# A change to a kernel

A Trainium2 kernel in Tile for eight cores. Each change is traced through the code before it is run; then its result is given, and at the end why.

## The inputs

From the reference program:

~~~python
D_MODEL = 1024
BATCH = 1
SEQ = 256
DEPTH = 2
GRID_W = 64
CTX_LEN = 256
M_HEADS = 4
M_DQK = 128
M_DV = 256
M_CHUNK = 64
M_QK = M_HEADS * M_DQK
M_V = M_HEADS * M_DV
M_GATES = 2 * 2 * M_HEADS
A_HEADS = 8
A_KV_HEADS = 2
A_GROUP = A_HEADS // A_KV_HEADS
A_HD = 128
A_Q = A_HEADS * A_HD
A_KV = A_KV_HEADS * A_HD
Q_BLOCK = 128
ROPE_THETA = 10000.0
C_WIDTH = D_MODEL
CONV_K = 3
D_FF = 4 * D_MODEL
N_MOD = 6
EPS = 1e-6
COL_SIZES = (M_QK, M_QK, M_V, M_V, M_GATES, A_Q, A_KV, A_KV, C_WIDTH, C_WIDTH, C_WIDTH, D_MODEL, D_MODEL, D_MODEL)
IN_COLS = sum(COL_SIZES)
kernel_name = 'hybrid_mlstm_gqa_shortconv_prefix_block'
_drawn_inputs = setup_float32
def setup_float32(seed: int = 0) -> dict:
    key = jax.random.key(0)
    ks = jax.random.split(key, 24)
    nrm = jax.random.normal
    f32 = jnp.float32
    ib = 0.1 * nrm(ks[8], (DEPTH, 2, 1, M_HEADS), f32)
    fb = 3.0 + jnp.linspace(0.0, 3.0, M_HEADS, dtype=f32)[None, None, None, :] + 0.1 * nrm(ks[9], (DEPTH, 2, 1, M_HEADS), f32)
    return {
        'x': nrm(ks[0], (BATCH, SEQ, D_MODEL), f32),
        'c': nrm(ks[1], (BATCH, D_MODEL), f32),
        'ctx': nrm(ks[2], (BATCH, CTX_LEN, D_MODEL), f32),
        'c_ctx': nrm(ks[3], (D_MODEL,), f32),
        'w_ada': nrm(ks[4], (DEPTH, D_MODEL, N_MOD * D_MODEL), f32) * (0.5 * D_MODEL ** -0.5),
        'b_ada': 0.02 * nrm(ks[5], (DEPTH, N_MOD * D_MODEL), f32),
        'norm1': 1.0 + 0.05 * nrm(ks[6], (DEPTH, D_MODEL), f32),
        'norm2': 1.0 + 0.05 * nrm(ks[7], (DEPTH, D_MODEL), f32),
        'w_in': nrm(ks[10], (DEPTH, D_MODEL, IN_COLS), f32) * D_MODEL ** -0.5,
        'mlstm_gate_b': jnp.concatenate([ib, fb], axis=2),
        'mlstm_norm': 1.0 + 0.05 * nrm(ks[11], (DEPTH, M_V), f32),
        'q_norm': 1.0 + 0.05 * nrm(ks[12], (DEPTH, A_HD), f32),
        'k_norm': 1.0 + 0.05 * nrm(ks[13], (DEPTH, A_HD), f32),
        'conv_w': nrm(ks[14], (DEPTH, CONV_K, C_WIDTH), f32) * CONV_K ** -0.5,
        'w_proj_m': nrm(ks[15], (DEPTH, M_V, D_MODEL), f32) * M_V ** -0.5,
        'w_proj_a': nrm(ks[16], (DEPTH, A_Q, D_MODEL), f32) * A_Q ** -0.5,
        'w_proj_c': nrm(ks[17], (DEPTH, C_WIDTH, D_MODEL), f32) * C_WIDTH ** -0.5,
        'w_out': nrm(ks[18], (DEPTH, D_MODEL, D_MODEL), f32) * D_MODEL ** -0.5,
        'w_up': nrm(ks[19], (DEPTH, D_MODEL, D_FF), f32) * D_MODEL ** -0.5,
        'w_down': nrm(ks[20], (DEPTH, D_FF, D_MODEL), f32) * D_FF ** -0.5,
        'final_norm': 1.0 + 0.05 * nrm(ks[21], (D_MODEL,), f32),
    }
def setup_float32(seed=0):
    import zlib
    import numpy as np
    out = dict(_drawn_inputs(seed))
    spreads = {}
    factors = {'mlstm_norm': 8.0, 'q_norm': 8.0, 'k_norm': 8.0}
    for name, (base, spread) in spreads.items():
        noise = np.random.default_rng([zlib.crc32(name.encode()), seed]).standard_normal(out[name].shape)
        drawn = base * np.exp(spread * noise) if base else spread * noise
        out[name] = __import__('jax').numpy.asarray(drawn.astype(out[name].dtype))
    for name, factor in factors.items():
        out[name] = (out[name] * factor).astype(out[name].dtype)
    return out
def setup_inputs():
    return {k: jnp.asarray(v).astype(jnp.bfloat16) for k, v in setup_float32(0).items()}
~~~

## The kernel

This version passes the check below. Parts that the changes do not touch are left out, as marked.

~~~python
import numpy as np
import concourse.bass as bass
from concourse import mybir
BF = mybir.dt.bfloat16
F32 = mybir.dt.float32
AF = mybir.ActivationFunctionType
OP = mybir.AluOpType
AX = mybir.AxisListType
EPS = 1e-6
COL = dict(mq=0, mk=512, mv=1024, mo=2048, mg=3072, aq=3088, ak=4112, av=4368,
           u=4624, gb=5648, gc=6672, ga=7696, gB=8720, gC=9744)
GROUPS = [list(range(8))]
NEG = -1.0e30
def input_shard_spec():
    return {}
def _tables():
    pos = np.arange(256)
    inv = 10000.0 ** (-np.arange(32, dtype=np.float32) / 32.0)
    ang = np.stack([pos // 64, pos % 64], -1).astype(np.float32)[:, :, None] * inv.astype(np.float32)
    cs, sn = np.cos(ang), np.sin(ang)
    cosf = np.stack([cs, cs], 2).reshape(256, 128)
    sinf = np.stack([-sn, sn], 2).reshape(256, 128)
# ... lines 23 to 35 left out
def kernel(tc, ins, outs):
    K(tc, ins, outs).run()
class K:
    def __init__(self, tc, ins, outs):
        self.tc, self.ins, self.outs, self.nc = tc, ins, outs, tc.nc
        self.last_mm = {}
    def mm(self, out, lhsT, rhs, start, stop, key):
        tc, nc = self.tc, self.nc
        i = nc.tensor.matmul(out, lhsT, rhs, start=start, stop=stop)
        self._chain(i, key)
        return i
    def tr(self, out, in_, ident, key):
        i = self.nc.tensor.transpose(out, in_, ident)
        self._chain(i, key)
        return i
    def _chain(self, i, key):
        k = id(key)
        if k in self.last_mm and not getattr(self, "ordered", False):
            self.tc.add_manual_dep(i.ins, self.last_mm[k][0].ins.name, mybir.DependencyInfo(
                mybir.DependencyClass.NoSync, mybir.DependencyReason.DATA), reason="bank order")
        self.last_mm[k] = (i, key)
    def psum(self, dt=F32):
        self.np_ = getattr(self, "np_", 0) + 1
        n = 512 if dt == F32 else 1024
        return self.pp.tile([128, n], dt, name=f"ps{self.np_}", tag="ps")
    def warm(self, n):
        p = self.psum()
        for _ in range(n):
            self.mm(p[:], self.ones[:], self.ones[:].unsqueeze(1).to_broadcast([128, 4, 128]), True, True, p)
    def sb(self, shape, dt, name, tag=None, bufs=None):
        kw = {}
        if bufs:
            kw["bufs"] = bufs
        return self.pool.tile(shape, dt, name=name, tag=tag or name, **kw)
    def keep(self, shape, dt, name):
        d = self.__dict__.setdefault("kept", {})
        if name not in d:
            d[name] = self.sb(shape, dt, name)
        return d[name]
    def rsqrt(self, ms, name):
        y = self.sb(list(ms.shape), F32, name + "y", tag="nwy", bufs=2)
        self.nc.gpsimd.tensor_scalar(y[:], ms, EPS, None, op0=OP.add)
        self.nc.gpsimd.tensor_tensor(y[:], y[:], self.mhalf[:].to_broadcast(list(ms.shape)), op=OP.pow)
        return y
    def rsqrt_act(self, src, shape, scale, name):
        x = self.sb(shape, F32, name + "l", tag="lnx", bufs=2)
        y = self.sb(shape, F32, name + "e", tag="lny", bufs=2)
        self.nc.scalar.activation(x[:], src, AF.Sqrt, bias=self.eps[:, 0:1], scale=scale)
        self.nc.vector.reciprocal(y[:], x[:])
        return y
    def act_table(self, f, dep=None):
        d = self.sb([128, 1], F32, "tdum", bufs=2)
        self.nc.scalar.activation(d[:], self.eps[:] if dep is None else dep, f, scale=0.0, bias=self.eps[:, 0:1])
    def run(self):
        tc, nc, ins = self.tc, self.nc, self.ins
        self.pid = pid = nc.partition_id()
        self.head = pid // 2
        self.half = pid % 2
        with tc.tile_pool(name="sb", bufs=1) as self.pool, \
                tc.tile_pool(name="w", bufs=1) as self.wp, \
                tc.tile_pool(name="ps", bufs=8, space=bass.MemoryType.PSUM) as self.pp:
            self.body()
    def after(self, inst, dep):
        self.tc.add_manual_dep(inst.ins, dep.ins.name, mybir.DependencyInfo(
            mybir.DependencyClass.Sync, mybir.DependencyReason.DATA), reason="DMA queue order")
    def ld(self, out, in_, gate=None):
        i = self.nc.sync.dma_start(out=out, in_=in_)
        if gate is not None:
            self.after(i, gate)
        return i
    def load_win(self, l, names, gate=None):
        nc, ins, wp, pid = self.nc, self.ins, self.wp, self.pid
        w = ins["w_in"]
        W = self.W
        def src(c0, off, n):
            return w[l, :, bass.ds(off + c0, n)].rearrange("(k p) c -> p k c", p=128)
        for nm in names:
            n = dict(mg=16, mv=256, mo=256, at=384).get(nm, 128)
            W[nm] = wp.tile([128, 8, n], BF, name=f"w{nm}{l}", tag="w" + nm)
# ... lines 115 to 124 left out
    def load_post(self, l, names, gate=None):
        nc, ins, wp, pid = self.nc, self.ins, self.wp, self.pid
        W = self.W
        for nm in names:
            if nm[0] == "p":
                W[nm] = wp.tile([128, 8, 128], BF, name=f"w{nm}{l}", tag="w" + nm)
                src = ins["w_proj_" + nm[1]][l, :, bass.ds(pid * 128, 128)].rearrange("(k p) c -> p k c", p=128)
            elif nm == "out":
                W[nm] = wp.tile([128, 8, 1024], BF, name=f"wout{l}", tag="wout")
# ... lines 134 to 136 left out
            elif nm == "up":
                W[nm] = wp.tile([128, 8, 512], BF, name=f"wup{l}", tag="wup")
                src = ins["w_up"][l, :, bass.ds(pid * 512, 512)].rearrange("(k p) c -> p k c", p=128)
            else:
                W[nm] = wp.tile([128, 4, 1024], BF, name=f"wdown{l}", tag="wdown")
                src = ins["w_down"][l, bass.ds(pid * 512, 512), :].rearrange("(j p) c -> p j c", p=128)
            self.ld(W[nm][:], src, gate)
    def load_ada(self, l, c0, n, parts, gate=None):
        o = 0
        for t in parts:
            m = t.shape[2]
            self.ld(t, self.ins["w_ada"][l, :, bass.ds(self.pid * n + (c0 + o), m)].rearrange("(k p) c -> p k c", p=128), gate)
            o += m
    def mods(self, parts, bias, dst):
        n = sum(t.shape[2] for t in parts) // 128
        pm = self.psum()
# ... lines 153 to 162 left out
    def body(self):
        tc, nc, ins, pid = self.tc, self.nc, self.ins, self.pid
        sb, psum = self.sb, self.psum
        from concourse.masks import make_identity
        q, g = nc.sync, nc.gpsimd
        self.W = {}
        ENG = mybir.EngineType
# ... lines 170 to 172 left out
        adaA = self.wp.tile([128, 8, 256], BF, name="adaA", tag="wmo")
# ... lines 174 to 181 left out
        self.modB0 = sb([128, 8, 4, 2], F32, "modB0")
# ... lines 183 to 193 left out
        with tc.manual_schedule(engines={ENG.PE, ENG.Activation, ENG.DVE, ENG.SP, ENG.Pool}):
# ... lines 195 to 208 left out
            with tc.collective(replica_groups=GROUPS, shared_outs=[self.modA[:]], sems=1) as cc:
# ... lines 210 to 233 left out
                for i in range(4):
                    s, j = divmod(i, 2)
                    if j == 0:
                        jk = sb([128, 1024], BF, "jk", tag="xo")
                        nc.scalar.activation(jk[:], xin[s][:, j, :], AF.Square, accum_out=hs[:, i:i + 1])
                    else:
# ... lines 240 to 246 left out
                D = sb([128, 2, 4, 128], BF, "D", tag="GS")
# ... lines 248 to 255 left out
            for k in range(8):
# ... lines 257 to 260 left out
                px.append(p)
            self.load_win(0, ("mg", "mk"), mA)
            self.load_win(0, ("mq", "mv"))
            q.dma_start(out=rows[16:20, :], in_=ins["b_ada"][0, bass.ds(pid * 512 + 2048, 512)].rearrange("(k p) -> k p", p=128))
            q.dma_start(out=rows[20:26, :], in_=ins["b_ada"][1, bass.ds(pid * 768, 768)].rearrange("(k p) -> k p", p=128))
            q.dma_start(out=rows[26:34, :], in_=ins["norm1"][1].rearrange("(k p) -> k p", p=128))
            self.load_win(0, ("at", "u"))
            q.dma_start(out=rows[34:50, :], in_=ins["norm2"][:, :].rearrange("l (k p) -> (l k) p", p=128))
            q.dma_start(out=rows[50:58, :], in_=ins["final_norm"][:].rearrange("(k p) -> k p", p=128))
            q.dma_start(out=rows[58:64, :], in_=ins["conv_w"][:, :, bass.ds(pid * 128, 128)].rearrange("l k p -> (l k) p"))
            self.load_win(0, ("gc", "gb", "mo"))
            q.dma_start(out=mgain_b[:], in_=ins["mlstm_norm"][:, bass.ds(self.head * 256, 256)].partition_broadcast(128))
            q.dma_start(out=xrow[0:32, :], in_=ins["x"][0, bass.ds(pid * 32, 32), :])
            q.dma_start(out=xrow[32:64, :], in_=ins["ctx"][0, bass.ds(pid * 32, 32), :])
            self.load_win(0, ("gC", "gB", "ga"))
        self.sel = sb([128, 2], F32, "sel")
# ... lines 277 to 288 left out
        G = sb([128, 8, 2], F32, "G00")
        nc.vector.scalar_tensor_tensor(G[:], sc1, 1.0, colA[:, 8:16].unsqueeze(2).to_broadcast([128, 8, 2]), op0=OP.add, op1=OP.mult)
        sh = self.modcol(0, 0)
        B0 = {}
        for s in range(2):
            B0["xn1_%d" % s] = sb([128, 8, 256], BF, f"xn1_{s}_0", tag=f"X{s}")
        for k in range(8):
            nc.scalar.activation(B0["xn1_1"][:, k, :], px[k][:, 256:512], AF.Identity, bias=sh[:, k, 1:2], scale=G[:, k, 1:2])
            nc.vector.tensor_scalar(B0["xn1_0"][:, k, :], px[k][:, 0:256], G[:, k, 0:1], sh[:, k, 0:1], op0=OP.mult, op1=OP.add)
        self.gb = sb([128, 2], F32, "gb")
        self.ngb = sb([128, 2], F32, "ngb")
# ... lines 300 to 303 left out
        def late_setup():
            pt2 = psum(BF)
            self.tr(pt2[:, 0:128], rows[:], ident[:], pt2)
            self.cols = cols = sb([128, 128], F32, "cols")
            nc.vector.tensor_copy(cols[:, 18:28], pt2[:, 16:26])
            nc.vector.tensor_copy(cols[:, 36:44], pt2[:, 26:34])
            nc.vector.tensor_copy(cols[:, 44:74], pt2[:, 34:64])
            pxt = psum(BF)
            for k in range(8):
                self.tr(pxt[:, k * 64:(k + 1) * 64], xrow[:, k * 128:(k + 1) * 128], ident[0:64, 0:64], pxt)
            self.xres = [sb([128, 8, 32], F32, f"xres{s}") for s in range(2)]
            for s in range(2):
                nc.vector.tensor_copy(self.xres[s][:], pxt[:, 0:512].rearrange("p (k s t) -> p k s t", k=8, s=2)[:, :, s, :])
        self.late_setup = late_setup
        with tc.manual_schedule(engines={ENG.PE, ENG.Pool}):
            self.ordered = True
            for nm in ("yc", "ya", "ym"):
                B0[nm] = sb([128, 8, 512], BF, f"{nm}0", tag=nm)
            adaB = self.wp.tile([128, 8, 512], BF, name="adaB", tag="wup")
            self.load_ada(0, 2048, 512, [adaB[:]])
            with tc.collective(replica_groups=GROUPS, shared_outs=[B0[nm][:] for nm in ("yc", "ya", "ym")] + [self.modB0[:]], sems=4) as cc:
                self.cc, self.sem_i = cc, 0
                W1 = {}
                def swap(f):
                    W0, self.W = self.W, W1
                    f()
                    self.W = W0
                def late():
                    late_setup()
                    self.load_post(0, ("out",), self.last_tm)
                def modb0():
                    self.mods([adaB[:]], self.cols[:, 18:22], self.modB0)
                    self.make_G(0, 1)
                    self.load_post(0, ("up",))
                    swap(lambda: self.load_win(1, ("u", "gc")))
                self.load_post(0, ("pc", "pa", "pm"))
                for _ in self.mixers(0, B0, {"late": late, "mod": modb0}):
                    pass
        with tc.manual_schedule(engines={ENG.PE, ENG.Pool, ENG.DVE, ENG.Activation}):
            B0.update(C0 := self.ybufs(0))
            B1 = {"xn1_%d" % s: sb([128, 8, 256], BF, f"xn1_{s}_1", tag=f"X{s}") for s in range(2)}
            with tc.collective(replica_groups=GROUPS, shared_outs=[t[:] for t in C0.values()] + [t[:] for t in B1.values()] + [self.modB1[:]], sems=11) as cc:
                self.cc, self.sem_i = cc, 0
                self.act_table(AF.Sqrt, self.th[:, 2, 0:1])
                shift_rows, s1, s2, sq2, stat2, up, down, fin = self.post(0, B0)
                xn = [None, None]
                th = self.last_th
                s1()
                swap(lambda: self.load_win(1, ("at",), (th, th, self.last_mb)))
                shift_rows(0)
                s2(0)
# ... lines 355 to 362 left out
                ada1 = [self.wp.tile([128, 8, c], BF, name=f"ada1{t}", tag=t) for t, c in (("wmo", 256), ("wgC", 128), ("wgB", 128), ("wga", 128), ("wmq", 128))]
                parts = [t[:] for t in ada1]
                self.load_ada(1, 0, 768, parts, self.last_r2)
                up(0, (1,))
                self.gains(1)
                up(1, (0,))
                down(0)
                swap(lambda: self.load_win(1, ("gb",), self.last_snd))
                up(1, (1,))
                self.mods(parts, self.cols[:, 22:28], self.modB1)
                swap(lambda: self.load_win(1, ("mg", "mk"), self.last))
                self.W, Wp = W1, self.W
                self.load_post(1, ("pc",), self.last)
# ... lines 376 to 379 left out
                def n0():
                    self.norm_ag(0, xn[0], 1, 0, 32, B1["xn1_0"])
                down(1, {1: n0})
                self.warm(3)
                swap(lambda: self.load_win(1, ("mq", "mv", "mo"), self.last_snd))
                swap(lambda: self.load_post(1, ("pa",), self.last_snd))
                def ctx():
                    xn[1] = fin(1)
                    self.norm_ag_a(1, xn[1], 1, 0, 32)
                def ctx2():
                    self.norm_ag_b(1, 1, 0, 32, B1["xn1_1"])
                    g.tensor_copy(self.spad[:, :, 0:65:64], self.modcol(1, 3))
# ... lines 392 to 394 left out
                next(l1)
            for nm in ("yc", "ya", "ym"):
                B1[nm] = sb([128, 8, 256], BF, f"{nm}1", tag=nm)
            with tc.collective(replica_groups=GROUPS, shared_outs=[B1[nm][:] for nm in ("yc", "ya", "ym")], sems=3) as cc:
                self.cc, self.sem_i = cc, 0
                next(l1, None)
            B1.update(C1 := self.ybufs(1))
            with tc.collective(replica_groups=GROUPS, shared_outs=[t[:] for t in C1.values()], sems=8) as cc:
                self.cc, self.sem_i = cc, 0
                self.act_table(AF.Sqrt, self.th[:, 2, 0:1])
                shift_rows, s1, s2, sq2, stat2, up, down, fin = self.post(1, B1)
# ... lines 406 to 415 left out
                for s in range(2):
                    xf[s] = fin(s)
            fin = [sb([128, 8, 128], BF, f"fin{s}", tag=("yc", "ya")[s]) for s in range(2)]
            rr = [sb([128, 8, 16], F32, f"rr{s}") for s in range(2)]
            with tc.collective(replica_groups=GROUPS, shared_outs=[f[:] for f in fin + rr], sems=4) as cc:
                self.cc, self.sem_i = cc, 0
                for s in range(2):
                    xb = sb([128, 8, 16], BF, "fxb", tag="nxb32", bufs=2)
# ... lines 424 to 434 left out
                            self.mm(pr[:, 0:1], rr[s][0:1].rearrange("p r t -> p (r t)"), self.onef[0:1, :], True, True, pr)
                    rc = sb([128, 1], F32, "rc", bufs=2)
                    nc.vector.tensor_copy(rc[:], pr[:, 0:1])
                    fs = sb([128, 1024], BF, f"fs{s}", tag=f"X{s}")
                    nc.scalar.activation(fs[:, 0:384], pf[0][:, 0:384], AF.Copy, scale=rc[:])
                    nc.vector.tensor_scalar(fs[:, 384:1024], pf[1][:, 0:640], rc[:], None, op0=OP.mult)
                    ov = self.outs[0][0, :, :].rearrange("(r q t) f -> q r t f", r=8, q=2, t=16)
                    nc.sync.dma_start(out=ov[s], in_=fs[:])
    def ybufs(self, l):
        sb = self.sb
        T = 256 if l == 0 else 128
        B = {}
        for s in range(2):
            B["ma%d" % s] = sb([128, 8, T // 8], BF, f"ma{s}_{l}", tag=f"ma{s}")
            B["sr%d" % s] = sb([128, 8, T // 8], BF, f"sr{s}_{l}", tag=f"sr{s}")
            B["xn2_%d" % s] = sb([128, 8, T], BF, f"xn2_{s}_{l}", tag=("P", "rSI")[s])
            B["rb%d" % s] = sb([128, 8, 8, T // 8], BF, f"rb{s}_{l}", tag=("xo", "rQ")[s])
        return B
    def bcast(self, dst, src, pat, kind="repeat"):
        return self.bcast_ap(dst[:], dst, src, pat, kind)
    def bcast_ap(self, dst_ap, dst, src, pat, kind="repeat"):
        cc = self.cc
        s = cc.sems[self.sem_i]
        self.sem_i += 1
        inc = cc.remote_dma_broadcast_einops(dst_ap, src, remote_sem=s, **{kind: pat})
        cc.wait_inc(s, inc, acquire=[dst_ap])
    def modcol(self, l, j):
        if l == 0 and j < 2:
            t, o = self.modA, j * 8
        elif l == 0:
            t, o = self.modB0, (j - 2) * 8
        else:
            t, o = self.modB1, j * 8
        return t[:].rearrange("p r u s -> p (r u) s")[:, o:o + 8, :]
    def make_G(self, l, which):
        j = 0 if which == 0 else 3
        g0 = (28 if which == 0 else 44) + l * 8
        G = self.sb([128, 8, 2], F32, f"G{l}{which}")
        gc = self.cols[:, g0:g0 + 8].unsqueeze(2).to_broadcast([128, 8, 2])
        if l == 0:
            self.nc.vector.scalar_tensor_tensor(G[:], self.modcol(l, j + 1), 1.0, gc, op0=OP.add, op1=OP.mult)
        else:
            self.nc.gpsimd.tensor_scalar(G[:], self.modcol(l, j + 1), 1.0, None, op0=OP.add)
            self.nc.gpsimd.tensor_tensor(G[:], G[:], gc, op=OP.mult)
        self.G[l, which] = G
    def square(self, x, t):
        sq = self.sb([128, 8, 32], BF, "sq", bufs=2)
        self.nc.scalar.activation(sq[:, :, 0:t], x[:], AF.Square)
        return sq
    def sumsq(self, sq, t):
        ps = self.psum()
        for k in range(8):
            self.mm(ps[:, 0:t], self.ones[:], sq[:, k, 0:t], k == 0, k == 7, ps)
        return ps
    def stat(self, x, t):
        return self.rsqrt_act(self.sumsq(self.square(x, t), t)[:, 0:t], [128, t], 1.0 / 1024, "st")
    def norm_ag(self, s, x, l, which, t, dst, ms=None):
        self.norm_ag_a(s, x, l, which, t)
        self.norm_ag_b(s, l, which, t, dst)
    def norm_ag_a(self, s, x, l, which, t):
        xg = self.sb([128, 8, 32], F32, "nxg", tag="mg0", bufs=2)
        self.nc.gpsimd.tensor_tensor(xg[:, :, 0:t], x[:], self.G[l, which][:, :, s:s + 1].to_broadcast([128, 8, t]), op=OP.mult)
        self.ng = xg, self.square(x, t)
    def norm_ag_b(self, ms, l, which, t, dst):
        nc, sb = self.nc, self.sb
        bc = lambda ap: ap[:, :, ms:ms + 1].to_broadcast([128, 8, t])
        xg, sq = self.ng
        r = self.rsqrt_act(self.sumsq(sq, t)[:, 0:t], [128, t], 1.0 / 1024, "st")
        nc.vector.tensor_tensor(xg[:, :, 0:t], xg[:, :, 0:t], r[:].unsqueeze(1).to_broadcast([128, 8, t]), op=OP.mult)
        xb = sb([128, 8, t], BF, "nxb", tag=f"nxb{t}", bufs=2)
        self.last_xn = nc.vector.tensor_tensor(xb[:], xg[:, :, 0:t], bc(self.modcol(l, 0 if which == 0 else 3)), op=OP.add)
        self.bcast_ap(dst[:].rearrange("p k (r t) -> p k r t", r=8), dst, xb[:], "R p k t -> S p k R t")
    def gains(self, l):
        sb, g = self.sb, self.nc.gpsimd
        self.GC = GC = sb([128, 2, 2, 128], F32, "GC")
        self.GS = GS = sb([128, 2, 2, 128], F32, "GS")
        qg = self.qkg[:, l, :, :]
        for i in range(2):
            g.tensor_tensor(GC[:, i], self.rope[:, i, 0, :].unsqueeze(1).to_broadcast([128, 2, 128]), qg, op=OP.mult)
        qgv = qg.rearrange("p j (a h f) -> p (j a) h f", a=2, h=2)
        for i in range(2):
            for h in range(2):
                sv = self.rope[:, i, 1, :].rearrange("p (a h f) -> p a h f", a=2, h=2)[:, :, h, :]
                for j in range(2):
                    g.tensor_tensor(GS[:, i, j].rearrange("p (a h f) -> p a h f", a=2, h=2)[:, :, h, :], sv, qgv[:, 2 * j:2 * j + 2, 1 - h, :], op=OP.mult)
    def mixers(self, l, B, hooks):
        nc, tc, sb, psum, W, mm = self.nc, self.tc, self.sb, self.psum, self.W, self.mm
        full = l == 0
        ns = 2 if full else 1
        n = ns * 256
        xl, xc = B["xn1_0"], B["xn1_1"]
        seg = (xc, xl)
        v, a_, g = nc.vector, nc.scalar, nc.gpsimd
        v2 = lambda ap: ap.rearrange("p (s t) -> p s t", s=2)
        st = {}
        xo = sb([128, 8, 2, 128], BF, f"xo{l}", tag="xo")
        SI = sb([128, 2, 512], F32, f"rSI{l}", tag="rSI")
        SP, IT = SI[:, 0, :], SI[:, 1, :]
        kT = sb([128, 512], BF, "kT")
        qT = sb([128, 2, 128], BF, "qT")
        VA = self.keep([128, 4, 257], BF, "VA")
        wgx = self.keep([128, 8, 128], BF, "wgx")
        ssq = sb([128, 8], F32, "ssq")
        if l == 0:
            v.memset(wgx[:], 0.0)
            g.memset(VA[:, :, 256:257], 1.0)
        g.memset(SI[:], 0.0)
        if not full:
            g.memset(ssq[:], 1.0)
        def own():
            self.last_xo = v.tensor_copy(xo[:, :, 0, :], xl[:, :, bass.ds(self.half * 128, 128)])
            if full:
                v.tensor_copy(xo[:, :, 1, :], xc[:, :, bass.ds(self.half * 128, 128)])
        def gate_w():
            wv = W["mg"][:].rearrange("p k (d t h) -> p k t d h", d=2, t=2)
            v.tensor_copy(wgx[:].rearrange("p k (t d m) -> p k t d m", t=2, d=2)[:, :, :, :, 0:1], wv[:, :, :, :, bass.ds(self.head, 1)])
        def gates(i):
            pg = st["pg", i] = psum()
            for k in range(8):
                mm(pg[:, 0:256], wgx[:, k, :], seg[i][:, k, :], k == 0, k == 7, pg)
        def gates_f(*segs):
            for i in segs:
                pg, o = st["pg", i], i * 256
                self.last_sp = a_.activation(SP[0:1, o:o + 256], pg[64:65, 0:256], AF.Softplus, bias=self.ngb[64:65, l:l + 1], scale=-1.0)
                a_.activation(SP[32:33, o:o + 256], pg[96:97, 0:256][:, ::-1], AF.Softplus, bias=self.ngb[96:97, l:l + 1], scale=-1.0)
        def gates_i(*segs):
            for i in segs:
                pg, o = st["pg", i], i * 256
                a_.activation(IT[0:1, o:o + 256], pg[0:1, 0:256], AF.Identity, bias=self.gb[0:1, l:l + 1])
                a_.activation(IT[32:33, o:o + 256], pg[32:33, 0:256][:, ::-1], AF.Identity, bias=self.gb[32:33, l:l + 1])
        def chain():
            self.act_table(AF.Exp, SP[:, 0:1])
            with tc.high_priority():
                NB = sb([128, 512], F32, "rNB")
                v.tensor_tensor_scan(NB[:], self.onef[:].to_broadcast([128, 512]), SP[:], 0.0, op0=OP.mult, op1=OP.add)
                A = sb([128, 512], F32, "rA")
                v.tensor_tensor(A[:], IT[:], NB[:], op=OP.add)
            Q = sb([128, 2, 512], F32, f"rQ{l}", tag="rQ")
            with tc.high_priority():
                TA = self.TA
                a_.copy(TA[0:1, :], A[0:1, :])
                a_.copy(v2(TA[32:33, :]), v2(A[32:33, :])[:, :, ::-1])
                g.tensor_tensor(TA[64:65, :], A[0:1, :], TA[0:1, :], op=OP.subtract)
                g.tensor_tensor(v2(TA[96:97, :]), v2(A[32:33, :])[:, :, ::-1], v2(TA[32:33, :]), op=OP.subtract)
                v.tensor_tensor_scan(Q[:, 0, :], A[:], A[:], 0.0, op0=OP.max, op1=OP.max)
            OWN = self.keep([128, 2, 2, 128], F32, "rOWN")
            if l == 0:
                g.memset(OWN[:], 0.0)
            def pick(e, q):
                q4 = Q[:, q, :].rearrange("p (s t) -> p s t", s=2)
                e.tensor_copy(OWN[0:1, q], q4[0:1, :, bass.ds(self.half * 128, 128)])
                e.tensor_copy(OWN[32:33, q, :, ::-1], q4[32:33, :, bass.ds((1 - self.half) * 128, 128)])
            with tc.high_priority():
                pick(v, 0)
                tm = self.TM[:].rearrange("p s t -> p (s t)")
                ow = OWN[:, 0].rearrange("p s t -> p (s t)")
                v.tensor_copy(tm[0:33, :], ow[0:33, :])
                self.last_tm = v.tensor_tensor(tm[64:97, :], ow[0:33, :], tm[0:33, :], op=OP.subtract)
            v.tensor_tensor(Q[:, 1, :], NB[:], Q[:, 0, :], op=OP.subtract)
            pick(v, 1)
            st.update(OWN=OWN)
        def split_rows(c0):
            A, TA, c1 = st["A"], self.TA, c0 + 256
            a_.copy(TA[0:1, c0:c1], A[0:1, c0:c1])
            self.last_ta = a_.copy(TA[32:33, c0:c1], A[32:33, c0:c1][:, ::-1])
            g.tensor_tensor(TA[64:65, c0:c1], A[0:1, c0:c1], TA[0:1, c0:c1], op=OP.subtract)
            g.tensor_tensor(TA[96:97, c0:c1], A[32:33, c0:c1][:, ::-1], TA[32:33, c0:c1], op=OP.subtract)
        def chain_lat():
            NB = st["NB"] = sb([128, 512], F32, "rNB")
            A = st["A"] = sb([128, 512], F32, "rA")
            Q = sb([128, 2, 512], F32, "rQ1", tag="rQ")
            OWN = st["OWN"] = self.keep([128, 2, 2, 128], F32, "rOWN")
# ... lines 607 to 610 left out
            for q, src in ((0, Q[:, 0, 256:512]), (1, NB[:, 256:512])):
                v.tensor_copy(OWN[0:1, q, 1, :], src[0:1, bass.ds(self.half * 128, 128)])
                v.tensor_copy(OWN[32:33, q, 1, ::-1], src[32:33, bass.ds((1 - self.half) * 128, 128)])
            split_rows(256)
        def chain_ctx():
            NB, A, OWN = st["NB"], st["A"], st["OWN"]
            r = slice(0, 33)
            mc = sb([128, 2], F32, "mc")
            v.tensor_tensor_scan(NB[r, 0:256], self.onef[r].to_broadcast([33, 256]), SP[r, 0:256], 0.0, op0=OP.mult, op1=OP.add)
            v.tensor_scalar(mc[r, 1:2], NB[r, 255:256], -1.0, None, op0=OP.mult)
            v.scalar_tensor_tensor(A[r, 0:256], NB[r, 0:256], NB[r, 255:256], IT[r, 0:256], op0=OP.subtract, op1=OP.add)
            v.tensor_reduce(mc[r, 0:1], A[r, 0:256], axis=AX.X, op=OP.max)
            split_rows(0)
            v.tensor_scalar(OWN[r, 0, 1, :], OWN[r, 0, 1, :], mc[r, 0:1], mc[r, 1:2], op0=OP.max, op1=OP.max)
            v.tensor_copy(self.TM[r, 1, :], OWN[r, 0, 1, :])
            self.last_tm = v.tensor_tensor(self.TM[64:97, 1, :], OWN[r, 0, 1, :], self.TM[r, 1, :], op=OP.subtract)
            v.tensor_tensor(OWN[r, 1, 1, :], OWN[r, 1, 1, :], OWN[r, 0, 1, :], op=OP.subtract)
        def mk(i):
            pk = psum()
            for k in range(8):
                mm(pk[:, 0:256], W["mk"][:, k, :], seg[i][:, k, :], k == 0, k == 7, pk)
            a_.copy(kT[:, i * 256:(i + 1) * 256], pk[:, 0:256])
        def mq():
            pq = psum()
            for k in range(8):
                mm(pq[:, 0:128 * ns], W["mq"][:, k, :], xo[:, k, 0:ns, :], k == 0, k == 7, pq)
            a_.activation(qT[:, 0:ns, :], pq[:, 0:128 * ns].rearrange("p (s t) -> p s t", t=128), AF.Copy, scale=128.0 ** -0.5)
        def mv(i):
            pv = psum()
            for j in range(2):
                for k in range(8):
                    mm(pv[:, j * 256:(j + 1) * 256], seg[i][:, k, j * 128:(j + 1) * 128], W["mv"][:, k, :], k == 0, k == 7, pv)
            a_.copy(VA[:, 2 * i:2 * i + 2, 0:256], pv[:].rearrange("p (j c) -> p j c", j=2))
        QK = sb([128, 4, 2, 128], BF, "QK")
        vA = sb([128, 4, 128], BF, "vA")
        qkT = sb([128, 2, 4, 128], BF, "qkT")
        def at(s):
            at_mm(s)
            at_sq(s)
            at_va(s)
            at_r(s)
            at_xn(s)
        def at_mm(s, js=(0, 1)):
            c0 = 0 if (full or s == 0) else 128
            pa = st.setdefault(("at", s), ([], c0))[0]
            for j in js:
                p = psum()
                for k in range(8):
                    mm(p[:, c0:384], (xl, xc)[s][:, k, j * 128:(j + 1) * 128], W["at"][:, k, c0:384], k == 0, k == 7, p)
                pa.append(p)
        def at_sq(s, js=(0, 1)):
            pa, c0 = st["at", s]
            junk = sb([128, 128], F32, "junk")
            for j in js:
                i, p = 2 * s + j, pa[j]
                if c0 == 0:
                    a_.activation(junk[:], p[:, 0:128], AF.Square, scale=128.0 ** -0.5, accum_out=ssq[:, 2 * i:2 * i + 1])
                a_.activation(junk[:], p[:, 128:256], AF.Square, scale=128.0 ** -0.5, accum_out=ssq[:, 2 * i + 1:2 * i + 2])
        def at_r(s):
            h = st["at", s][1] // 128
            st["ra", s] = self.rsqrt(ssq[:, 4 * s + h:4 * s + 4:1 + h], "ra")
        def at_va(s):
            for j in range(2):
                a_.copy(vA[:, 2 * s + j, :], st["at", s][0][j][:, 256:384])
        def at_xn(s):
            pa, c0 = st["at", s]
            ra = st["ra", s]
            qg = self.qkg[:, l, :, :]
            if s == 0:
                XN = st["XN"] = sb([128, 2, 2, 128], F32, "XN")
# ... lines 681 to 687 left out
        def rope():
            XN = st["XN"]
            XA = sb([128, 2, 2, 128], F32, "XA")
            XB = sb([128, 2, 2, 128], F32, "XB")
            f = lambda ap: ap.rearrange("p a b (x h f) -> p (a b x) h f", x=2, h=2)
            g.tensor_tensor(f(XB[:])[:, :, 0, :], f(XN[:])[:, :, 1, :], f(self.GS[:])[:, :, 0, :], op=OP.mult)
            v.tensor_tensor(XA[:], XN[:], self.GC[:], op=OP.mult)
            v.tensor_tensor(f(XB[:])[:, :, 1, :], f(XN[:])[:, :, 0, :], f(self.GS[:])[:, :, 1, :], op=OP.mult)
            v.tensor_tensor(QK[:, 0:2], XA[:], XB[:], op=OP.add)
        def at_t():
            pt = psum(BF)
            for i in range(4):
                for j in range(2):
                    if j == 0 and not full and i >= 2:
                        continue
                    self.tr(pt[:, (j * 4 + i) * 128:(j * 4 + i + 1) * 128], QK[:, i, j, :], self.ident[:], pt)
            nq = 4 if full else 2
            v.tensor_copy(qkT[:, 0, 0:nq, :], pt[:, 0:128 * nq].rearrange("p (i t) -> p i t", t=128))
            a_.copy(qkT[:, 1], pt[:, 512:1024].rearrange("p (i t) -> p i t", t=128))
        def conv_mm(mid=None):
            pgc, pu, pgb = psum(), psum(), psum()
            sv2 = lambda p: p[:, 0:n].rearrange("p (s t) -> p s t", t=256)
            gcs = sb([128, 2, 256], F32, "gcs")
            for nm, p in (("gc", pgc), ("u", pu), ("gb", pgb)):
                if mid and nm == "gb":
                    mid()
                for i in range(ns):
                    for k in range(8):
                        mm(p[:, i * 256:(i + 1) * 256], W[nm][:, k, :], (xl, xc)[i][:, k, :], k == 0, k == 7, p)
                if nm == "gc":
                    a_.copy(gcs[:, 0:ns, :], sv2(pgc))
            cu = self.keep([128, 2, 258], F32, "cu")
            if l == 0:
                g.memset(cu[:], 0.0)
            v.tensor_tensor(cu[:, 0:ns, 1:257], sv2(pu), gcs[:, 0:ns, :], op=OP.mult)
            if mid:
                hooks["ctx2"]()
            cw = lambda kk: self.cols[:, 68 + 3 * l + kk:69 + 3 * l + kk]
            ct = sb([128, 2, 256], F32, "ctmp")
            a_.activation(ct[:, 0:ns, :], cu[:, 0:ns, 1:257], AF.Copy, scale=cw(1))
            v.scalar_tensor_tensor(ct[:, 0:ns, :], cu[:, 0:ns, 0:256], cw(0), ct[:, 0:ns, :], op0=OP.mult, op1=OP.add)
            v.scalar_tensor_tensor(ct[:, 0:ns, :], cu[:, 0:ns, 2:258], cw(2), ct[:, 0:ns, :], op0=OP.mult, op1=OP.add)
            yc = sb([128, 512], BF, "yc_s")
            v.tensor_tensor(yc[:, 0:n].rearrange("p (s t) -> p s t", t=256), ct[:, 0:ns, :], sv2(pgb), op=OP.mult)
            st["yc"] = yc
        def conv_out():
            self.bcast(B["yc"], st["yc"][:, 0:n], "R p f -> S p R f")
        sc = 128.0 ** -0.5
        P = sb([128, 4, 512], BF, f"P{l}", tag="P")
        mx = sb([128, 4], F32, "mx")
        den = sb([128, 4], F32, "den")
        def scores(*tiles):
            scores_a(*tiles)
            scores_b(*tiles)
# ... lines 742 to 756 left out
        def scores_b(*tiles):
            for i in tiles:
                pv_, nk = sp[i]
                v.reciprocal(den[:, i:i + 1], den[:, i:i + 1])
                v.tensor_scalar(P[:, i, 0:nk], P[:, i, 0:nk], den[:, i:i + 1], None, op0=OP.mult)
        PT = sb([128, 4, 256], BF, "PT")
# ... lines 763 to 777 left out
        def pv_mm():
            py = psum()
            for kt in range(4):
                mm(py[:, 0:256], vA[:, kt, :], PT[:, kt, :], kt == 0, kt == 3, py)
            if full:
                for kt in range(2):
                    mm(py[:, 256:512], vA[:, 2 + kt, :], PTc[:, kt, :], kt == 0, kt == 1, py)
            ya = sb([128, 512], BF, "ya_s")
            a_.copy(ya[:, 0:n], py[:, 0:n])
            self.bcast(B["ya"], ya[:, 0:n], "R p f -> S p R f")
        og = sb([128, 2, 256], F32, "og")
        def mo():
            po = psum()
            for i in range(ns):
                for k in range(8):
                    mm(po[:, i * 256:(i + 1) * 256], xo[:, k, i, :], W["mo"][:, k, :], k == 0, k == 7, po)
            a_.activation(og[:, 0:ns, :], po[:, 0:n].rearrange("p (s t) -> p s t", t=256), AF.Tanh, scale=0.5)
            g.tensor_scalar(og[:, 0:ns, :], og[:, 0:ns, :], 0.5, 0.5, op0=OP.mult, op1=OP.add)
            g.tensor_tensor(og[:, 0:ns, :], og[:, 0:ns, :], self.mgain[:, l:l + 1, :].to_broadcast([128, ns, 256]), op=OP.mult)
        flo = sb([128, 2, 2], F32, "flo")
        def columns():
            pc = psum()
            OWN = st["OWN"]
            for i in range(ns):
                mm(pc[:, i * 2:i * 2 + 2], OWN[:, 1, 1 - i, :], self.sel[:], True, True, pc)
            a_.activation(flo[:, :, 0:ns], pc[:, 0:2 * ns].rearrange("p (s d) -> p d s", d=2), AF.Exp)
        def s_mm():
            pS = psum()
            if full:
                pS2 = psum()
                mm(pS[:, 0:256], kT[:, 0:128], qT[:, ::-1, :], True, True, pS)
                mm(pS[:, 256:512], kT[:, 128:256], qT[:], True, True, pS)
                mm(pS2[:, 0:128], kT[:, 256:384], qT[:, 0, :], True, True, pS2)
                mm(pS2[:, 128:256], kT[:, 384:512], qT[:, 0, :], True, True, pS2)
                st["S"] = ((pS, 512), (pS2, 256))
            else:
                for i in range(4):
                    mm(pS[:, i * 128:(i + 1) * 128], kT[:, i * 128:(i + 1) * 128], qT[:, 0, :], True, True, pS)
                st["S"] = ((pS, 512),)
        E = [sb([128, 768], BF, f"E{d}") for d in range(2)]
        def weights(d, prod=True):
            TA, TM = self.TA, self.TM
            on = self.nsel[:, d, :]
            pR = psum()
            def blk(p, c0, w, i):
                mm(p[:, c0:c0 + w], TA[:, i * 128:(i + 1) * 128], self.selb[:, d:d + 1].to_broadcast([128, w]), False, False, p)
            if full:
                mm(pR[:, 0:256], on, TM[:], True, False, pR)
                blk(pR, 0, 256, 0)
                mm(pR[:, 0:128], self.ident[:], self.mask[:, d, 0, :], False, True, pR)
                mm(pR[:, 256:512], on, TM[:, ::-1, :], True, False, pR)
                blk(pR, 256, 256, 1)
                mm(pR[:, 384:512], self.ident[:], self.mask[:, d, 1, :], False, True, pR)
                pR2 = psum()
                mm(pR2[:, 0:256], on, TM[:, 1:2, :].to_broadcast([128, 2, 128]), True, False, pR2)
                blk(pR2, 0, 128, 2)
                blk(pR2, 128, 128, 3)
                mm(pR2[:, 0:256], self.ident[:], self.mask[:, d, :, :], False, True, pR2)
                R = (pR, pR2)
            else:
                mm(pR[:], on, TM[:, 1:2, :].to_broadcast([128, 4, 128]), True, False, pR)
                for i in range(4):
                    blk(pR, i * 128, 128, i)
                mm(pR[:, 256:512], self.ident[:], self.mask[:, d, :, :], False, True, pR)
                R = (pR,)
            c = 0
            for (S, w), p in zip(st["S"], R):
                a_.activation(E[d][:, c:c + w], p[:, 0:w], AF.Exp)
                c += w
            if prod:
                weighted(d)
        def weighted(d):
            c = 0
            for S, w in st["S"]:
                v.tensor_tensor(E[d][:, c:c + w], S[:, 0:w], E[d][:, c:c + w], op=OP.mult)
                c += w
        dn = sb([128, 2, 2], F32, "dn")
        HM = sb([128, 2, 256], F32, "HM")
        hs = sb([128, 2], F32, "hs")
        YM = sb([128, 2, 256], BF, "YM")
        num = {}
        def num_mm(d, s):
            p = psum()
            if s == 0:
                bl = ((128, 0), (256, 1), (512, 2), (640, 3)) if full else ((0, 0), (128, 1), (256, 2), (384, 3))
            else:
                bl = ((0, 0), (384, 1))
            for b, (c0, i) in enumerate(bl):
                mm(p[:, 0:257], E[d][:, c0:c0 + 128], VA[:, i, :], b == 0, b == len(bl) - 1, p)
            num[d, s] = p
        def combine():
# ... lines 869 to 885 left out
        def combine_y():
            rh = st["rh"]
            for s in range(ns):
                v.scalar_tensor_tensor(YM[:, s, :], HM[:, s, :], rh[:, s:s + 1], og[:, s, :], op0=OP.mult, op1=OP.mult)
        def ym_out():
            pt = psum(BF)
            for s in range(ns):
                for dv in range(2):
                    c0 = (dv * ns + s) * 128
                    self.tr(pt[:, c0:c0 + 128], YM[:, s, dv * 128:(dv + 1) * 128], self.ident[:], pt)
            yms = sb([128, 512], BF, "ym_s")
            self.last_ym = a_.copy(yms[:, 0:n], pt[:, 0:n])
            self.bcast(B["ym"], yms[:, 0:n], "R p f -> S p R f")
        self.th = sb([128, 3, 512], F32, "th")
        def branch(b):
            nm = ("gC", "gB", "ga")[b]
            p = psum()
            for i in range(ns):
                for k in range(8):
                    mm(p[:, i * 256:(i + 1) * 256], W[nm][:, k, :], (xl, xc)[i][:, k, :], k == 0, k == 7, p)
            self.last_th = a_.activation(self.th[:, b, 0:n], p[:, 0:n], AF.Tanh, scale=0.5)
        hook = lambda nm: hooks.get(nm, lambda: None)()
        if full:
            gate_w()
            gates(0), gates(1)
            gates_f(0, 1)
            gates_i(0, 1)
            own()
            chain()
            self.gains(0)
            mk(0), mk(1), mq()
            mv(0), mv(1)
            at(0)
            rope()
            s_mm(), weights(0), weights(1), columns()
            at(1)
            hook("late")
            conv_mm(), conv_out()
            hook("mod")
            at_t()
            num_mm(0, 0), num_mm(1, 0)
            num_mm(0, 1), num_mm(1, 1)
            scores(0, 1)
            mo()
            scores(2, 3)
            combine()
            combine_y()
            branch(0)
            p_t()
            pv_mm()
            ym_out()
            branch(1)
            branch(2)
        else:
            own()
            gate_w()
            conv_mm(hooks["ctx"])
# ... lines 943 to 945 left out
            gates_i(1)
            mk(1)
            mq()
            chain_lat()
            at_mm(0, (0,))
# ... lines 951 to 968 left out
            at_va(1)
            mk(0)
            mv(1)
            at_xn(0)
            rope()
            at_xn(1)
            s_mm()
            weights(0, False), weights(1, False)
            weighted(0)
            at_t()
            mv(0)
            weighted(1)
            columns()
            scores_a(0, 1)
            num_mm(0, 0), num_mm(1, 0)
# ... lines 984 to 994 left out
    def post(self, l, B):
        nc, sb, psum, W, mm = self.nc, self.sb, self.psum, self.W, self.mm
        v, a_, g = nc.vector, nc.scalar, nc.gpsimd
        full = l == 0
        T = 256 if full else 128
        t = T // 8
        def cols(ap, s):
            if full:
                return ap[:, s * 256:(s + 1) * 256]
            return ap.rearrange("p (r q t) -> p r q t", r=8, q=2)[:, :, s, :]
        def ymk(s, h, dv):
            if full:
                y = B["ym"][:].rearrange("p r (v s t) -> p r v s t", v=2, s=2)
                return y[:, 2 * h:2 * h + 2, dv, s, :]
            y = B["ym"][:].rearrange("p r (v a q t) -> p r v a q t", v=2, a=4, q=2)
            return y[:, 2 * h:2 * h + 2, dv, :, s, :]
# ... lines 1011 to 1041 left out
        def prep(gate):
            i = g.tensor_tensor(gG[:], self.modcol(l, 2), self.G[l, 1][:], op=OP.mult)
            self.after(i, gate)
            if full:
                g.tensor_copy(spad[:, :, 0:65:64], self.modcol(l, 3))
            for s in range(2):
                xG[s] = sb([128, 8, t], F32, f"xG{s}", tag=("rNB", "rA")[s])
                g.tensor_tensor(xG[s][:], xold(s), bc(self.G[l, 1][:], s), op=OP.mult)
        def shift_rows(h):
            p = psum()
            for k in range(8):
                mm(p[0:65, 0:256], spad[:, k, :], W["up"][:, k, h * 256:(h + 1) * 256], k == 0, k == 7, p)
            a_.copy(brow[0:65, h * 256:(h + 1) * 256], p[0:65, 0:256])
        def stage1():
            proj(0, 0)
            proj(1, 0)
            if not full:
                shift_rows(0)
            proj(0, 1)
            prep(self.last_mg)
            proj(1, 1)
            if not full:
                shift_rows(1)
            proj(0, 2)
            proj(1, 2)
# ... lines 1067 to 1082 left out
        def sq2(s):
            sqs[s] = self.square(newx[s], t)
        def stat2(s):
            ps = self.sumsq(sqs[s], t)
            sr = sb([128, t], BF, "srow", bufs=2)
            a_.activation(sr[:], ps[:, 0:t], AF.Sqrt, bias=self.eps[:, 0:1], scale=1.0 / 1024)
            self.bcast(B["sr%d" % s], sr[:], "R p t -> S p R t")
            y = sb([128, t], F32, "r2", bufs=2)
            v.tensor_scalar(y[:], ps[:, 0:t], 1.0 / 1024, EPS, op0=OP.mult, op1=OP.add)
            self.last_r2 = v.reciprocal(y[:], y[:])
            gr[s] = grt[:, s]
            g.tensor_tensor(gr[s], y[:].unsqueeze(1).to_broadcast([128, 8, t]), bc(self.modcol(l, 5), s), op=OP.mult)
        hh = {}
        def up(s, half=(0, 1)):
            if 0 in half:
                hh[s] = sb([128, 4, 256], BF, f"hh{s}", tag=("XA", "XB")[s])
# ... lines 1099 to 1112 left out
        def down(s, mid=None):
            self.partial(s, lambda ct: [(W["down"][:, j, ct * 128:(ct + 1) * 128], hh[s][:, j, 0:T]) for j in range(4)], B["rb%d" % s], T, mid)
        def fin(s):
            p = psum()
            r = B["rb%d" % s]
            for k in range(8):
                mm(p[:, 0:T], self.ident[:], r[:, k].rearrange("p c t -> p (c t)"), k == 0, k == 7, p)
            xn = sb([128, 8, t], F32, f"xf{s}_{l}", tag=f"xres{s}")
            v.tensor_tensor(xn[:], p[:, 0:T].rearrange("p (c t) -> p c t", c=8), gr[s], op=OP.mult)
            v.tensor_tensor(xn[:], xn[:], newx[s][:], op=OP.add)
            return xn
        return shift_rows, stage1, stage2, sq2, stat2, up, down, fin
    def partial(self, s, f, dst, T, mid=None):
        nc, sb, psum, mm = self.nc, self.sb, self.psum, self.mm
# ... lines 1127 to 1141 left out
~~~

## The check

Each version is built for the chip and then run in the instruction-level simulator with its race detector on. The run must end, and the outputs must be finite and agree with the reference within bounds. A version can fail by a data race, a semaphore race, a deadlock, NaN or inf, wrong values, a read of memory that it has not written, or a refusal by the build. The simulator fills memory that was never written with NaN and refuses most reads of bytes that still belong to an earlier tile. Tile gives a tile its slot at its first write; tiles of one tag take their slots in the order in which the code first writes them, while other ready work may be reordered; a deadlock over slots is found when the kernel is built.

## Change 1, to the kernel above

~~~diff
--- before.py
+++ after.py
@@ -1,6 +1,7 @@
 import numpy as np
 import concourse.bass as bass
 from concourse import mybir
+from concourse.replica_groups import get_cc_xor_peer_info
 BF = mybir.dt.bfloat16
 F32 = mybir.dt.float32
 AF = mybir.ActivationFunctionType
@@ -319,9 +320,11 @@
             self.ordered = True
             for nm in ("yc", "ya", "ym"):
                 B0[nm] = sb([128, 8, 512], BF, f"{nm}0", tag=nm)
+            kT = self.keep([128, 512], BF, "kT")
+            VA = self.keep([128, 4, 257], BF, "VA")
             adaB = self.wp.tile([128, 8, 512], BF, name="adaB", tag="wup")
             self.load_ada(0, 2048, 512, [adaB[:]])
-            with tc.collective(replica_groups=GROUPS, shared_outs=[B0[nm][:] for nm in ("yc", "ya", "ym")] + [self.modB0[:]], sems=4) as cc:
+            with tc.collective(replica_groups=GROUPS, shared_outs=[B0[nm][:] for nm in ("yc", "ya", "ym")] + [self.modB0[:], kT[:], VA[:]], sems=5) as cc:
                 self.cc, self.sem_i = cc, 0
                 W1 = {}
                 def swap(f):
@@ -450,6 +453,23 @@
             B["xn2_%d" % s] = sb([128, 8, T], BF, f"xn2_{s}_{l}", tag=("P", "rSI")[s])
             B["rb%d" % s] = sb([128, 8, 8, T // 8], BF, f"rb{s}_{l}", tag=("xo", "rQ")[s])
         return B
+    def pair_send(self, parts, acquire):
+        cc = self.cc
+        sem = cc.sems[self.sem_i]
+        self.sem_i += 1
+        inc = 0
+        for arm in self.tc.SwitchCoreId([mybir.EngineType.Pool], n=256):
+            to = get_cc_xor_peer_info(arm.logical, 1, node_id_4=arm.node_id_4)
+            aps = parts(arm.logical % 2)
+            eng = [e for e in range(16) if to.peer_dma_mask >> e & 1]
+            width = [ap.shape[-1] for ap in aps]
+            cut = [len(eng) * sum(width[:i]) // sum(width) for i in range(len(aps) + 1)]
+            cc.remote_dma_fused([bass.RemoteDMATransfer(
+                dma_engine_mask=sum(1 << e for e in eng[cut[i]:cut[i + 1]]), srcs=[ap],
+                dsts=[bass.Dst(ap, rid=to.peer_routing_id, pnc=to.peer_pid, write_sem=sem.sem)],
+                alu_op=bass.HOSTGEN_ALU_COPY) for i, ap in enumerate(aps)])
+            inc = len(eng)
+        cc.wait_inc(sem, inc, acquire=acquire)
     def bcast(self, dst, src, pat, kind="repeat"):
         return self.bcast_ap(dst[:], dst, src, pat, kind)
     def bcast_ap(self, dst_ap, dst, src, pat, kind="repeat"):
@@ -530,7 +550,7 @@
         xo = sb([128, 8, 2, 128], BF, f"xo{l}", tag="xo")
         SI = sb([128, 2, 512], F32, f"rSI{l}", tag="rSI")
         SP, IT = SI[:, 0, :], SI[:, 1, :]
-        kT = sb([128, 512], BF, "kT")
+        kT = self.keep([128, 512], BF, "kT")
         qT = sb([128, 2, 128], BF, "qT")
         VA = self.keep([128, 4, 257], BF, "VA")
         wgx = self.keep([128, 8, 128], BF, "wgx")
@@ -630,6 +650,23 @@
             for k in range(8):
                 mm(pk[:, 0:256], W["mk"][:, k, :], seg[i][:, k, :], k == 0, k == 7, pk)
             a_.copy(kT[:, i * 256:(i + 1) * 256], pk[:, 0:256])
+        kT4 = kT[:].rearrange("p (s h t) -> p s h t", s=2, h=2)
+        VA4 = VA[:].rearrange("p (s h) c -> p s h c", s=2)
+        def kv_own(*ii):
+            n2 = len(ii)
+            s0 = 1 - ii[-1]
+            pk, pv = psum(), psum()
+            xi = xo[:, :, ii[0]:ii[-1] + 1, :][:, :, ::-1, :] if n2 == 2 else xo[:, :, ii[0]:ii[0] + 1, :]
+            for k in range(8):
+                mm(pk[:, 0:128 * n2], W["mk"][:, k, :], xi[:, k], k == 0, k == 7, pk)
+            for j, i in enumerate(ii[::-1]):
+                for k in range(8):
+                    mm(pv[:, j * 256:(j + 1) * 256], xo[:, k, i, :], W["mv"][:, k, :], k == 0, k == 7, pv)
+            a_.copy(kT[:].rearrange("p (s c) -> p s c", s=2)[:, s0:s0 + n2, bass.ds(self.half * 128, 128)], pk[:, 0:128 * n2].rearrange("p (s t) -> p s t", t=128))
+            a_.copy(VA4[:, s0:s0 + n2, bass.ds(self.half, 1), 0:256],
+                    pv[:, 0:256 * n2].rearrange("p (s h c) -> p s h c", h=1, c=256))
+        def kv_send():
+            self.pair_send(lambda h: [kT4[:, s, h, :] for s in range(2)] + [VA4[:, s, h, :] for s in range(2)], [kT[:], VA[:]])
         def mq():
             pq = psum()
             for k in range(8):
@@ -913,14 +950,15 @@
             own()
             chain()
             self.gains(0)
-            mk(0), mk(1), mq()
-            mv(0), mv(1)
+            kv_own(0, 1)
+            mq()
+            kv_send()
             at(0)
             rope()
-            s_mm(), weights(0), weights(1), columns()
             at(1)
             hook("late")
             conv_mm(), conv_out()
+            s_mm(), weights(0), weights(1), columns()
             hook("mod")
             at_t()
             num_mm(0, 0), num_mm(1, 0)
~~~

### Trace

1. The diff, hunk by hunk.
   - Import: `get_cc_xor_peer_info`, used only in `pair_send`.
   - Collective in `body`: `kT` ([128, 512] bf16) and `VA` ([128, 4, 257] bf16) are created with `keep` before the collective and added to `shared_outs`; `sems` goes from 4 to 5.
   - `pair_send`: a switch on Pool over core ids, one fused remote DMA per arm, and one `cc.wait_inc`.
   - `mixers`: `kT` becomes a kept tile, so layer 1 reuses it.
   - `kv_own` and `kv_send`: two PSUM tiles from tag `ps`, copies into the core's own half, then a send to the peer.
   - Call order in layer 0: `mk`, `mv` replaced by `kv_own(0, 1)`, `mq()`, `kv_send()`; `s_mm` to `columns` moved behind `conv_out()`.

2. Semaphores of the layer-0 collective. `kv_send` takes `cc.sems[0]`, and `conv_out` takes 1 through `bcast_ap`. The `modB0` exchange is in the left-out part of `mods`; the old total of 4 covered it with `yc`, `ya` and `ym`. One more gives 5. Each use advances `sem_i`, and `pair_send` advances it once outside the arm loop, so no index is reused. The count closes.

3. Do the halves carry the right keys? `seg = (xc, xl)`, so context is segment 0. With `ii = (0, 1)`, `n2 = 2` and `s0 = 1 - 1 = 0`. `xo` index 0 is `xl` and 1 is `xc`; `[:, :, ::-1, :]` puts `xc` first, so `pk[:, 0:128]` is context and `pk[:, 128:256]` is latent. For half 1 the copy goes to kT columns 128:256 and 384:512, which are tiles 1 and 3. For half 0 they are 0:128 and 256:384. This agrees with `s_mm`.
   For values, `ii[::-1]` gives i = 1 at j = 0 (`pv` columns 0:256), then i = 0 (256:512). The destination `VA4[:, 0:2, half, 0:256]` is VA tile 2s + half, and the source view is [128, 2, 1, 256], the same shape. The indices close.

4. PSUM in `kv_own`. `pk` uses 256 fp32 columns of one bank and `pv` uses 512, exactly 2 KiB. In `pv` the group j = 1 starts after j = 0 has ended. The Trainium skill says a starting matmul clears bits and not data, so columns 0:256 keep their finished sums. ScalarE reads PSUM and writes SBUF, which is legal. No fault.

5. The send. `parts(arm.logical % 2)` gives [128, 128] twice and [128, 257] twice, with source and destination the same AP. Widths sum to 770. With 16 engines, the cuts are 0, 16*128//770 = 2, 4096//770 = 5, 8208//770 = 10, 16: shares of 2, 3, 5 and 6 engines. With 8 engines they are 0, 1, 2, 5, 8; with 4 they are 0, 0, 1, 2, 4, whose first mask would be empty. The real mask is not printed. `inc = len(eng)` is that of the last arm; it assumes one increment per engine and equal counts in all arms. This stays open, and no failure follows from it.

6. Who writes the remotely received bytes? On core 0, its peer core 1 writes `VA4[:, s, 1, :]`, tiles 1 and 3, all 257 columns, column 256 included. Core 0's own `a_.copy` writes `VA4[:, 0:2, 0, 0:256]`, tiles 0 and 2: disjoint. The kT halves are likewise disjoint.
   But core 0 also executes `g.memset(VA[:, :, 256:257], 1.0)` for l == 0. That covers column 256 of all four tiles, including tiles 1 and 3. The same bytes receive core 1's DMA.

7. Does something order that memset before the peer's write? The memset is inside `self.mixers(0, ...)`, called after `with tc.collective(..., shared_outs=[..., kT[:], VA[:]])` is entered. The collective announces that the shared outputs may be written; in the printed order nothing touching VA stands before that point, so the announcement has no memset to wait for.
   Core 1's send waits for its own `kv_own` copies and its own column memset, which it reads as source. Those are core 1's instructions and say nothing of core 0's Pool. The earlier exchange of `modA` precedes the memset on both cores, so it does not order it either.

8. Could the receiver's wait order it? `cc.wait_inc(sem, inc, acquire=acquire)` orders later accesses on core 0 behind the arrival of the DMA. The memset is an earlier access on core 0; no edge runs from its completion to core 1's issue. Core 0's own outgoing send does follow the memset, but core 1 does not wait for it before sending. The two writes are therefore unordered, though both store 1.0 and the memset will usually be long finished. Equal values do not supply an order. If the builder delayed its ready signal until after the memset, the pair would be ordered; no printed line does that.

9. Was this true before? Previously VA was local only, and the other shared outputs (`yc`, `ya`, `ym`) have no printed local write inside the collective. So a local write into another core's landing area is new.

10. Remaining places. Could the moved order hang? PE now performs `at(0)`, `at(1)`, `late` and `conv_mm` before `s_mm` needs the peer's kT. The peer's send depends on its `kv_own` and Pool work before it, none of which needs this core's send. No cycle appears.
    `weights` still follows `chain`, which writes TM and TA; `late` still finds `last_tm`. `num_mm` still follows `weights`. Layer 1 rewrites kT and VA only after the layer-0 readers and the acquired arrival. kT keeps its size, so space does not grow.

11. Weighing. Arithmetic, layout, semaphore count and order on PE close. The engine split depends on unseen masks. The one fault followed to the end is column 256 of the peer's VA tiles: a local Pool memset and a remote DMA with no edge between them. The forecast is a data race reported there, with the timing of the ready signal as the main doubt.

Verdict before the run: it fails with a data race (chance of passing: 35 in 100).

### Result

The version failed with a data race.

~~~text
concourse.bass_interp.WorkerRaceCondition: Worker process crashed during simulation: 1 (exit code 1), 6 (exit code 1), 7 (exit code 1)
Worker 1 raised bass_rust.RaceCondition: Multi-core race on VA_385: prior op issued by core 0, current op issued by core 1 (detected on core 0)
WRITE(VA_385) without proper synchronization with prior op WRITE(VA_385) which is core 0 Pool instruction #27, but this WRITE is only synchronized with core 0 Pool instructions through #20.
Prior Instruction I-402 :  PL Memset wait:S[DMAHOSTGEN2_88]>=16 out=[dt.bfloat16@VA_385_set+256:[[1028, 128], [257, 4]]] mode=Const constant=16256  update:S[Pool_88]++1 layer=timed_kernel
Current Instruction I-527 :  PL RemoteDMAHostgenTriggerAnt wait:S[monotonic_255]>=R[Pool_monotonic_255_cnt] out=[dt.bfloat16@kT_384_set+128:[[512, 128], [1, 128]], dt.bfloat16@kT_384_set+384:[[512, 128], [1, 128]], dt.bfloat16@VA_385_set+257:[[1028, 128], [1, 257]], dt.bfloat16@VA_385_set+771:[[1028, 128], [1, 257]]] in=[dt.bfloat16@kT_384_set+128:[[512, 128], [1, 128]], dt.bfloat16@kT_384_set+384:[[512, 128], [1, 128]], dt.bfloat16@VA_385_set+257:[[1028, 128], [1, 257]], dt.bfloat16@VA_385_set+771:[[1028, 128], [1, 257]]] local_sem_update=SyncUpdate(sync_type='semaphore', id=135, ant_name='DM [cut]
Prior Instruction Traceback:
File "kernel.py", line 38, in kernel
K(tc, ins, outs).run()
File "kernel.py", line 98, in run
self.body()
File "kernel.py", line 343, in body
for _ in self.mixers(0, B0, {"late": late, "mod": modb0}):
~~~

## Trying a fix

Step 6 found this fault and step 7 the missing order: Memset I-402 is core 0's Pool #27, and core 1's send I-527 is synchronized only through #20. Sending `0:256` suffices, since every core writes column 256 itself; kT has no such overlap.

~~~diff
--- before.py
+++ after.py
@@ -667,5 +667,5 @@
                     pv[:, 0:256 * n2].rearrange("p (s h c) -> p s h c", h=1, c=256))
         def kv_send():
-            self.pair_send(lambda h: [kT4[:, s, h, :] for s in range(2)] + [VA4[:, s, h, :] for s in range(2)], [kT[:], VA[:]])
+            self.pair_send(lambda h: [kT4[:, s, h, :] for s in range(2)] + [VA4[:, s, h, 0:256] for s in range(2)], [kT[:], VA[:]])
         def mq():
             pq = psum()
~~~

Core 1 then writes VA elements 257 to 512 and 771 to 1026; the memset writes 256, 513, 770 and 1027, so no byte is shared. Widths sum to 768, and with 16 engines the cuts stay 0, 2, 5, 10, 16. Space and semaphores are unchanged. The main risks are a later fault that the early stop hid, in the copies interleaved with the peer's halves or in the engine counts; neither shows in the printed lines. Chance of passing: 77 in 100.

The patched version failed with a data race.

~~~text
concourse.bass_interp.WorkerRaceCondition: Worker process crashed during simulation: 1 (exit code 1), 3 (exit code 1), 5 (exit code 1)
Worker 1 raised bass_rust.RaceCondition: Multi-core race on VA_385: prior op issued by core 0, current op issued by core 1 (detected on core 0)
WRITE(VA_385) without proper synchronization with prior op WRITE(VA_385) which is core 0 Pool instruction #27, but this WRITE is only synchronized with core 0 Pool instructions through #20.
The two writes touch different bytes of one aligned 4-byte SBUF block, which the hardware read-modify-writes as a unit.
Prior Instruction I-402 :  PL Memset wait:S[DMAHOSTGEN2_88]>=16 out=[dt.bfloat16@VA_385_set+256:[[1028, 128], [257, 4]]] mode=Const constant=16256  update:S[Pool_88]++1 layer=timed_kernel
[cut]
~~~

### A second try, on top of the first

The first patch fell short: it removed the shared bytes, but not the shared 4-byte blocks. The visible part again names core 0's Memset I-402, Pool #27, with core 1's write ordered only through #20; the line of core 1's instruction is cut. With rows of 257 bf16 elements, element 256 is bytes 512 and 513, while core 1's part starts at element 257, byte 514, in the same block. That part ends with element 512, bytes 1024 and 1025; the memset's element 513 completes that block. Row 3 repeats both. The change's division of VA between two writing cores set this off. A repair needs block-aligned rows: 258 elements are 516 bytes, so each column 256 shares a block only with unused column 257. This needs no order between cores, whereas an earlier memset would rest on the ready signal. The kT parts start at multiples of 256 bytes.

~~~diff
--- before.py
+++ after.py
@@ -322,5 +322,5 @@
                 B0[nm] = sb([128, 8, 512], BF, f"{nm}0", tag=nm)
             kT = self.keep([128, 512], BF, "kT")
-            VA = self.keep([128, 4, 257], BF, "VA")
+            VA = self.keep([128, 4, 258], BF, "VA")
             adaB = self.wp.tile([128, 8, 512], BF, name="adaB", tag="wup")
             self.load_ada(0, 2048, 512, [adaB[:]])
@@ -553,5 +553,5 @@
         kT = self.keep([128, 512], BF, "kT")
         qT = sb([128, 2, 128], BF, "qT")
-        VA = self.keep([128, 4, 257], BF, "VA")
+        VA = self.keep([128, 4, 258], BF, "VA")
         wgx = self.keep([128, 8, 128], BF, "wgx")
         ssq = sb([128, 8], F32, "ssq")
@@ -901,5 +901,5 @@
                 bl = ((0, 0), (384, 1))
             for b, (c0, i) in enumerate(bl):
-                mm(p[:, 0:257], E[d][:, c0:c0 + 128], VA[:, i, :], b == 0, b == len(bl) - 1, p)
+                mm(p[:, 0:257], E[d][:, c0:c0 + 128], VA[:, i, 0:257], b == 0, b == len(bl) - 1, p)
             num[d, s] = p
         def combine():
~~~

Peer data now fills whole blocks: bytes 516 to 1027 and 1548 to 2059 on core 0. The memset's blocks start at 512, 1028, 1544 and 2060, and the local copies are disjoint too. VA grows from 2056 to 2064 bytes per partition, both padded to 2080. The matmul still reads 257 columns, so unused column 257 is never read. The remaining risk is a hidden later race or a left-out use of VA's full row. Chance of passing: 83 in 100.

The patched version passed the check.

The run confirms that 258-element rows together with a send of `0:256` pass; the patched version was not run on a chip. The first try's "Sending `0:256` suffices" is false, as its own run shows. The wider rows were not run without the narrower send. The patch cures the fault and adds no order between cores. It gives up one unused column per row and the remote copy of column 256, and the exchange and the new call order stay.

## Why change 1 failed

A write to a shared buffer needs synchronization with another core's write to the same bytes; that rule comes from the first message. The second message gives a wider one: a write by a core's own engine and another core's DMA write to different bytes of one aligned 4-byte SBUF block conflict too, because the hardware reads, modifies and writes the block as a unit. Disjoint bytes are therefore not enough where one core's engine and another core's DMA write one row boundary without order.

In the passing kernel VA was not shared, so the same memset met only local accesses, and Tile orders those that touch its bytes.

On a chip both writes store 1.0 in column 256 of the tiles that the peer sends, so the bytes of column 256 that both write end the same in either order. By the second message's account its neighbour is not safe: a block rewritten for column 256 may put back an old value of the first or last element that the peer sent.

The trace in hindsight. Steps 6 to 8 decided it. Step 6 compares bytes, which was enough for column 256; its remark that the copies are disjoint also holds by 4-byte blocks on core 0, the only core it follows. On core 1 it does not: in change 1 the peer's elements 256 and 770 share blocks with elements 257 and 771, the first of the local copy's rows 1 and 3, and no printed line orders the two writes. The narrower send removed that overlap as well. Step 8 names the equal values of column 256, and does not consider the neighbouring elements in the same blocks; the first patched version met that. Step 9's list of the earlier shared outputs leaves out `modB0`. The cuts in step 5 recount correctly. The first result settles the doubt that steps 8 and 11 left open: the ready signal did not cover the memset. Step 5's engine masks stay unprinted, and the patched version passed with them. Step 2 rested on the left-out part of `mods`.

To carry over. When a local buffer becomes a shared output of a collective, check each local write left inside the collective, constant columns included, against what a peer sends, on both cores of a pair. Where nothing orders a local engine's write and the peer's write, they must share no aligned 4-byte block of SBUF, and not only no byte.
